# Layer stack: convolution, sparse, gated-linear and windowed attention, gated feed-forward

A Trainium2 kernel in Tile, and a series of changes to it. Each change is traced through the code, then its result is given.

The kernel runs a chain of blocks in phases. Each phase opens its own tile pools with a fixed number of slots per tag and a map from use to PSUM tag. In `nsa`, `tm_chunk` projects tokens on the tensor engine into PSUM, and `evac` functions on the scalar, vector and pool engines scale by `rt` and apply head norms and RoPE; transposes on the tensor engine then lead back into `kT` and `qT`. `attend` steps through score, transpose and output work for each unit; `fill` slips the matmuls of later projections between steps, and the `ev` table places the compression path at numbered steps. Compression multiplies windows of 32 tokens by `nsa_w1`, applies a GELU and builds short keys and values, which `cmp_probs` and `few_keys` fold into the same output bank. Tile orders all reads and writes of a tile and hands a slot on when its last reader is done.

## The inputs

The reference program's inputs, by name, type and shape:

~~~text
x: float32 [1, 256, 1024]
positions: int32 [256]
norm_mix: float32 [2, 1024]
norm_ffn: float32 [2, 1024]
ffn_w_in: float32 [2, 1024, 5632]
ffn_w_out: float32 [2, 2816, 1024]
conv_w_in: float32 [1, 1024, 2048]
conv_b_in: float32 [1, 2048]
conv_w_dw: float32 [1, 31, 1024]
conv_b_dw: float32 [1, 1024]
conv_ln_g: float32 [1, 1024]
conv_ln_b: float32 [1, 1024]
conv_w_out: float32 [1, 1024, 1024]
nsa_w_in: float32 [1, 1024, 2608]
nsa_q_gain: float32 [1, 64]
nsa_k_gain: float32 [1, 3, 64]
nsa_cmp_pos: float32 [1, 2, 32, 64]
nsa_cmp_w1: float32 [1, 2, 2048, 64]
nsa_cmp_b1: float32 [1, 2, 64]
nsa_cmp_w2: float32 [1, 2, 64, 64]
nsa_w_out: float32 [1, 1024, 1024]
s5_lam_re: float32 [0, 64, 64]
s5_lam_im: float32 [0, 64, 64]
s5_log_step: float32 [0, 64]
s5_b_re: float32 [0, 64, 64, 16]
s5_b_im: float32 [0, 64, 64, 16]
s5_c_re: float32 [0, 64, 16, 64]
s5_c_im: float32 [0, 64, 16, 64]
s5_d: float32 [0, 1024]
s5_w_glu: float32 [0, 1024, 2048]
s5_b_glu: float32 [0, 2048]
pool_w: float32 [0, 4, 256, 256]
pool_scale: float32 [0, 1024]
meta_tokens_2: float32 [16, 1024]
norm_gains_2: float32 [2, 6, 1024]
w_ffn_in_2: float32 [2, 2, 1024, 5632]
w_ffn_out_2: float32 [2, 2, 2816, 1024]
gla_w_in_2: float32 [1, 1024, 3088]
gla_w_gate_2: float32 [1, 16, 512]
gla_b_gate_2: float32 [1, 512]
gla_norm_2: float32 [1, 256]
gla_w_out_2: float32 [1, 1024, 1024]
kv_norm_2: float32 [1024]
w_kv_2: float32 [1024, 512]
swa_w_q_2: float32 [1, 1024, 1024]
swa_sinks_2: float32 [1, 16]
swa_w_out_2: float32 [1, 1024, 1024]
~~~

## The kernel

This version passes the check below. Parts that the changes do not touch are left out, as marked.

~~~python
import math
from contextlib import ExitStack, contextmanager, nullcontext
import numpy as np
import concourse.bacc as _bacc
import concourse.bass as bass
import concourse.tile as tile
from concourse import mybir
F32 = mybir.dt.float32
F32R = mybir.dt.float32r
BF16 = mybir.dt.bfloat16
I32 = mybir.dt.int32
AF = mybir.ActivationFunctionType
ALU = mybir.AluOpType
AX = mybir.AxisListType
PSUM = bass.MemoryType.PSUM
P = 128
D = 1024
KD = D // P
SEQ = 256
NM = 16
L2 = SEQ + NM
FF = 2816
MF = FF // P
UW = 2048
CW = 31
EPS = 1e-6
LN_EPS = 1e-5
NEG = -1e30
# ... lines 29 to 39 left out
def pairs(n):
    return [i // 2 + (i % 2) * (n // 2) for i in range(n)]
def cols(v):
    v = np.asarray(v)
    return np.moveaxis(v.reshape(v.shape[:-1] + (v.shape[-1] // P, P)), -1, 0)
# ... lines 45 to 103 left out
def shape_consts():
# ... lines 105 to 132 left out
    o["rep"] = np.tile(np.eye(16, dtype=f), (1, 4))
    o["trig"] = np.ascontiguousarray(np.broadcast_to(tab, (P, 16)))
    return o
TAPS = {
# ... lines 137 to 145 left out
BANKS = dict.fromkeys("abcd", 2)
COMMON = ("fg", "fs", "fu", "sq", "sqacc", "rv", "ry", "rq", "r", "rr", "rtok", "pv", "tl")
# ... lines 148 to 173 left out
    def all(self):
        for _ in range(KD):
            self.feed()
        return self
NSA_FILL = {-1: 28, 0: 20, 1: 16, 2: 16, 3: 16, 4: 8, 5: 8, 6: 8, 7: 8, 8: 8, 9: 8}
SWA_FILL = {-1: 24, 0: 8, 1: 8, 2: 9}
SWA_Q1 = 5
NDUM = 20
NWARM = 28
class B:
    def __init__(self, tc, nc, a, ctx):
        self.tc, self.nc, self.a = tc, nc, a
        pool = lambda **k: ctx.enter_context(tc.tile_pool(**k))
# ... lines 187 to 197 left out
    def name(self, s):
        self.n += 1
        return f"{s}_{self.n}"
    def t(self, pool, shape, dt=F32, tag=None, **k):
        return pool.tile(shape, dt, tag=tag, name=self.name(tag), **k)
    def small(self, tag, n=L2, dt=F32, **k):
        return self.t(self.sp if tag in COMMON else self.ph, [P, n], dt, tag, **k)
    def big(self, *shape, tag="big", dt=F32, parts=P):
        return self.t(self.bp, [P] + list(shape), dt, tag, bufs=self.nbig[tag])[:parts]
    @contextmanager
    def phase(self, name, psum, **nbig):
        with ExitStack() as ctx:
            pool = lambda **k: ctx.enter_context(self.tc.tile_pool(reuse_waits="tile", **k))
            self.nps, self.nbig = psum, nbig
            self.nth = {}
            self.bp = pool(name=name + "_big", bufs=1)
            self.ph = pool(name=name + "_ph", bufs=2)
            yield
    def ps(self, use="pm"):
        n = self.nth.get(use, 0)
        self.nth[use] = n + 1
        groups = self.nps[use]
        tag = groups[n % len(groups)]
        return self.t(self.pp, [P, 512], F32, "ps" + tag, bufs=BANKS[tag])
    def after(self, i):
        return nullcontext() if i is None else self.tc.issue_after(i.ins)
    def pe(self, fn, *a, **k):
# ... lines 225 to 228 left out
        return i
    def mm(self, *a, **k):
        return self.pe(self.nc.tensor.matmul, *a, **k)
    @contextmanager
# ... lines 233 to 367 left out
    def rsqrt(self, ps, T, eps, tag="r", half=1.0):
# ... lines 369 to 379 left out
        return r
    def pow_rsqrt(self, out, src, n, scale):
        nc = self.nc
        v = self.small("pv", 16)[:, :n]
        nc.vector.tensor_scalar(v, src, scale, EPS, op0=ALU.mult, op1=ALU.add)
        nc.gpsimd.tensor_tensor(out=out, in0=v, in1=self.mhalf[:, :n], op=ALU.pow)
    def residual(self, src, T, pre):
        nc = self.nc
        def done(m, ps):
            nc.vector.tensor_add(src[m], src[m], ps)
            pre.feed()
        return done
# ... lines 392 to 417 left out
    def ffn(self, pre, done):
        nc = self.nc
        T = pre.T
        r = pre.r
        hhi, hlo = [], []
        big = [None, None]
        st = {}
        def evac(m, ps):
            i, s = divmod(m, 2)
            if s == 0:
                g = self.small("fg", bufs=2)[:, :T]
                nc.vector.tensor_mul(g, ps, r)
                st["s"] = self.small("fs", bufs=2)[:, :T]
                nc.scalar.activation(st["s"], g, AF.Silu)
                nc.gpsimd.tensor_mul(st["s"], st["s"], r)
                return
            if i % 4 == 0:
                big[:] = [self.big(4, L2, dt=F32R) for _ in range(2)]
            u = self.small("fu", bufs=2)[:, :T]
            nc.vector.tensor_mul(u, ps, st["s"])
            hi, lo = big[0][:, i % 4, :T], big[1][:, i % 4, :T]
            self.split(hi, lo, u)
            hhi.append(hi)
            hlo.append(lo)
        self.linear(2 * MF, KD, T, pre.hi, pre.lo, evac)
        self.linear(KD, MF, T, hhi, hlo, done)
    def conv(self, src, done):
        nc = self.nc
        T = SEQ
        H = CW - 1
# ... lines 448 to 474 left out
        self.late_consts()
        def taps_dve(c, j0, j1, bias):
            u = us[c]
            acc = self.big(T, tag="cy")
# ... lines 479 to 485 left out
            return acc
        def taps_pool(c, j0, j1, bias):
            u = us[c]
            acc = self.big(T, tag="cy")
# ... lines 490 to 497 left out
            return acc
        def taps_pe(c, j0, j1, bias):
            ps = self.ps("tap")[:, :T]
            for j in range(j0, j1):
# ... lines 502 to 515 left out
        def evac(m, ps):
            c, s = divmod(m, 2)
            if s == 0:
                a = self.small("fu", bufs=2)[:, :T]
                nc.vector.tensor_mul(a, ps, r)
                st["a"] = a
                return
            g = self.small("fg", bufs=2)[:, :T]
            nc.vector.tensor_mul(g, ps, r)
            sg = self.small("fs", bufs=2)[:, :T]
            i = nc.scalar.activation(sg, g, AF.Sigmoid, bias=cc[:, 1, c:c + 1], scale=1.0)
            u = self.big(H + T, tag="u")
            nc.gpsimd.memset(u[:, :H], 0.0)
            nc.vector.scalar_tensor_tensor(u[:, H:], st["a"], cc[:, 0, c:c + 1], sg, op0=ALU.add, op1=ALU.mult)
            us.append(u)
            taps(c, ("dve", "pool"))
            if c == 0:
                return
            with self.after(i):
                for cj in todo[:-(-len(todo) // (KD - c))]:
                    dg = self.big(P, tag="dg")
                    nc.scalar.activation(dg, self.ident, AF.Copy, scale=wd[:, cj[0], cj[1]:cj[1] + 1])
                    diag[cj] = dg
                    todo.remove(cj)
# ... lines 540 to 582 left out
    def trig_tables(self):
        nc = self.nc
        v = nc.vector
        MG = float(1.5 * 2 ** 23)
        n = 16
        pf = self.small("tpf", 2, bufs=1)
        v.tensor_copy(pf, self.pos)
        ang = self.small("tang", n, bufs=1)
        a3 = ang.rearrange("p (t f) -> p t f", t=2)
        v.tensor_tensor(out=a3, in0=pf.unsqueeze(2).to_broadcast([P, 2, 8]),
                        in1=self.trig[:, None, :8].to_broadcast([P, 2, 8]), op=ALU.mult)
        pb = self.small("tpb", 2 * n, BF16, bufs=1)
        pp = self.small("tpp", 3 * n, bufs=1)
        rest = ang
        for i in range(2):
            v.tensor_copy(pb[:, i * n:(i + 1) * n], rest)
            v.tensor_copy(pp[:, i * n:(i + 1) * n], pb[:, i * n:(i + 1) * n])
            nxt = self.small(f"tr{i}", n, bufs=1)
            v.tensor_sub(nxt, rest, pp[:, i * n:(i + 1) * n])
            rest = nxt
        v.tensor_copy(pp[:, 2 * n:], rest)
        x = self.small("tx", 8 * 3 * n, bufs=1)
        for c in range(8):
            v.tensor_scalar(x[:, c * 3 * n:(c + 1) * 3 * n], pp, self.trig[:, 8 + c:9 + c], None, op0=ALU.mult)
        def frac(o, i):
            y = self.small("ty", 8 * 3 * n, bufs=1)[:, :i.shape[1]]
            v.tensor_scalar(y, i, MG, None, op0=ALU.add)
            v.tensor_scalar(y, y, -MG, None, op0=ALU.add)
            v.tensor_sub(o, i, y)
        frac(x, x)
        tot = self.small("ttot", n, bufs=1)
        v.tensor_reduce(tot, x.rearrange("p (c n) -> p n c", n=n), axis=AX.X, op=ALU.add)
        two = self.small("ttwo", 2 * n, bufs=1)
        v.tensor_copy(two[:, n:], tot)
        v.tensor_scalar(two[:, :n], tot, 0.25, None, op0=ALU.add)
        frac(two, two)
        v.tensor_scalar(two, two, 0.4999999, -0.4999999, op0=ALU.min, op1=ALU.max)
        cs = self.small("tcs", 2 * n, bufs=1)
        nc.scalar.activation(cs, two, AF.Sin, scale=2.0 * math.pi)
        out = self.t(self.cp, [P, 2, 2, 16], tag="rope")
        for tb in range(2):
            c, s = cs[:, tb * 8:tb * 8 + 8], cs[:, n + tb * 8:n + tb * 8 + 8]
            v.tensor_copy(out[:, tb, 0, :8], c)
            v.tensor_copy(out[:, tb, 0, 8:], c)
            v.tensor_scalar(out[:, tb, 1, :8], s, -1.0, None, op0=ALU.mult)
            v.tensor_copy(out[:, tb, 1, 8:], s)
        self.rope = [out[:, tb] for tb in range(2)]
    def apply_rope(self, eng, x, nh, tab):
        a = self.small("ra", 128)[:, :nh * 16].rearrange("p (h d) -> p h d", d=16)
        b = self.small("rb", 128)[:, :nh * 16].rearrange("p (h d) -> p h d", d=16)
        bc = lambda i, lo, n: tab[:, i:i + 1, lo:lo + n].to_broadcast([P, nh, n])
        eng.tensor_mul(a, x[:, :, :16], bc(0, 0, 16))
        eng.tensor_mul(b[:, :, :8], x[:, :, 8:16], bc(1, 0, 8))
        eng.tensor_mul(b[:, :, 8:], x[:, :, :8], bc(1, 8, 8))
        eng.tensor_add(x[:, :, :16], a, b)
    def tm_chunk(self, cols, xhi, xlo, evac, mid=None):
        ws = [self.unit() for _ in range(2)]
        rest = []
        for i, c in enumerate(cols):
            ps = self.ps()
            for kk in range(KD):
                hi, lo = ws[kk // 4]
                q = slice(kk % 4 * 512, kk % 4 * 512 + 512)
                xh, xl = xhi[kk][:, c:c + P], xlo[kk][:, c:c + P]
                for a, w in ((xh, hi), (xl, hi), (xh, lo)):
                    self.mm(ps, lhsT=a, rhs=w[:, q], start=(kk == 0 and a is xh and w is hi),
                            stop=(kk == KD - 1 and w is lo))
                    yield rest
                if i and kk == mid:
                    self.do(rest)
            rest += evac(i, ps)
    @staticmethod
    def go(chunk, n=None):
        rest = []
        while n is None or n > 0:
            r = next(chunk, None)
            if r is None:
                break
            rest = r
            n = n and n - 1
        return rest
    @staticmethod
    def do(rest):
        while rest:
            rest.pop(0)()
    def head_norm(self, x, nh, gain):
        nc = self.nc
        sq = self.small("hsq", 512, bufs=1)[:, :nh * 64].rearrange("p (h d) -> p h d", d=64)
        nc.scalar.activation(sq, x, AF.Square)
        ss = self.small("hss", 16)[:, :nh]
        nc.vector.tensor_reduce(ss, sq, axis=AX.X, op=ALU.add)
        f = self.small("hf", 16)[:, :nh]
        self.pow_rsqrt(f, ss, nh, 1.0 / 64)
        nc.vector.tensor_mul(x, x, f.unsqueeze(2).to_broadcast([P, nh, 64]))
        nc.vector.tensor_mul(x, x, gain[:, None, :].to_broadcast([P, nh, 64]))
    def transposes(self, ins, evac, width=P, use="tp"):
        nc = self.nc
        ps = self.ps(use)
        for i, s in enumerate(ins):
            n = s.shape[0]
            f = 1
            for d in s.shape[1:]:
                f *= d
            self.pe(nc.tensor.transpose, ps[:f, i * width:i * width + n], s, self.ident[:n, :n])
        evac(ps)
    def dup_T(self, x, evac, n=P):
        nc = self.nc
        d = self.small("kd", 512).rearrange("p (h s d) -> p h s d", s=2, d=64)
        nc.vector.tensor_copy(d[:, :, 0], x)
        nc.gpsimd.tensor_copy(d[:, :, 1], x)
        return lambda: self.transposes([d[:n, g].rearrange("p s d -> p (s d)") for g in range(4)], evac, width=n,
                                       use="misc")
    def q_block(self, ps, scale, gain, tab, dst):
        nc = self.nc
        q = self.small("qr", 512).rearrange("p (h d) -> p h d", d=64)
        nc.scalar.activation(q, ps.rearrange("p (h d) -> p h d", d=64), AF.Copy, scale=scale)
        if gain is not None:
            self.head_norm(q, 8, gain)
        self.apply_rope(nc.gpsimd, q, 8, tab)
        return [lambda: self.transposes(
            [q[:, 2 * j:2 * j + 2].rearrange("p h d -> p (h d)") for j in range(4)],
            lambda t: nc.vector.tensor_copy(dst, t.rearrange("p (g t) -> p g t", g=4)), use="misc")]
    @staticmethod
    def units(half):
        u = [(1, [[4 * g, 4 * g + 2], [4 * g + 1, 4 * g + 3]], g) for g in (2 * half, 2 * half + 1)]
        return u + [(0, [[8 * half + s + 2 * i for i in range(4)] for s in range(2)], None)]
    def attend(self, jobs, fill, events, finish):
        nc = self.nc
        seq = [(j, s) for j in range(len(jobs)) for s in range(2)]
        ps_, pTs, out, prev = {}, {}, {}, {}
        def scores(j, s):
            half, (tb, banks, g), qT, kT, v, masks, softmax, last = jobs[j]
            heads = banks[s]
            n, nk = len(heads), len(masks) * P
            ps = self.ps("sc")[:, :n * nk].rearrange("p (h n) -> p h n", n=nk)
            pr = slice(64 * s, 64 * s + 64)
            end = max(i for i, m in enumerate(masks) if m is not None)
            for i, h in enumerate(heads):
                self.mm(ps[:, i], lhsT=qT[pr, (h % 8) // 2, tb * P:(tb + 1) * P], rhs=kT(h // 4)[pr, :nk],
                        start=True, stop=False)
                for kb, m in enumerate(masks):
                    if m is not None:
                        self.mm(ps[:, i, kb * P:(kb + 1) * P], lhsT=self.identb, rhs=m, start=False, stop=(kb == end))
            p = self.big(n, nk, tag="p")
            softmax(ps, p, heads)
            ps_[j, s] = p
        def turn(j, s):
            p, g = ps_.pop((j, s)), jobs[j][1][2]
            pT = pTs[j, s] = self.big(2, 2 * P, tag="pT")
            def evac(t):
                t = t.rearrange("p (f t) -> p f t", f=2)
                if s:
                    nc.scalar.activation(pT, t, AF.Copy)
                else:
                    nc.vector.tensor_copy(pT, t)
            self.transposes([p[:, i, f * P:(f + 1) * P] if g is not None else p[:, 2 * f + i]
                             for f in range(2) for i in range(2)], evac)
        def outputs(j):
            half, (tb, banks, g), qT, kT, v, masks, softmax, last = jobs[j]
            first = (half, tb) not in out
            if first:
                out[half, tb] = self.ps("o").rearrange("p (j t) -> p j t", j=4)
            o = out[half, tb]
            for f in range(2):
                gg = 2 * half + f if g is None else g
                js = slice(2 * (gg % 2), 2 * (gg % 2) + 2)
                for s in range(2):
                    self.mm(o[64 * s:64 * s + 64, js].rearrange("p j t -> p (j t)"), lhsT=v(0 if g is None else f, gg),
                            rhs=pTs[j, s][:, f], start=(first and f == 0), stop=False)
            if last:
                finish(half, tb, o)
        LAG = 2
        for step in range(len(seq) + LAG + 1):
            if step < len(seq):
                scores(*seq[step])
            for e in events.get(step, ()):
                e()
            fill(step)
            if 0 <= step - LAG < len(seq):
                turn(*seq[step - LAG])
            i = step - LAG - 1
            if i >= 0 and i % 2:
                outputs(i // 2)
    def normalise(self, p, rc, pool):
        if pool:
            self.nc.gpsimd.tensor_mul(p, p, rc.unsqueeze(2).to_broadcast(list(p.shape)))
            return
        for i in range(p.shape[1]):
            self.nc.vector.tensor_scalar(p[:, i], p[:, i], rc[:, i:i + 1], None, op0=ALU.mult)
    def few_T(self, p):
        pT = self.small("cpT", 256)[:64].rearrange("p (g t) -> p g t", g=2)
        self.transposes([p[:, 4 * g:4 * g + 4].rearrange("p h n -> p (h n)") for g in range(2)],
                        lambda t: self.nc.scalar.activation(pT, t[:64, :256].rearrange("p (g t) -> p g t", g=2), AF.Copy))
        return pT
    def few_keys(self, o, pT, v, half):
        for j in range(4):
            vj = v[:, 2 * half + j // 2, 2 * (j % 2):2 * (j % 2) + 2]
            self.mm(o[:, j], lhsT=vj.rearrange("p i d -> p (i d)"), rhs=pT[:, j // 2], start=False, stop=(j == 3))
    def heads_done(self, o, st, half, tb):
        if tb:
            st[half] = [self.big(4, SEQ, tag="kT", dt=F32R) for _ in range(2)]
        hi, lo = [t[:, :, tb * P:(tb + 1) * P] for t in st[half]]
        self.split(hi, lo, o)
    def out_proj(self, st, done):
        hi, lo = [[st[k // 4][i][:, k % 4] for k in range(KD)] for i in range(2)]
        self.linear(KD, KD, SEQ, hi, lo, done)
    def nsa(self, pre, done):
        nc = self.nc
        cols = (0, P)
        T = pre.T
        G, R = 4, 4
        xhi, xlo = pre.hi, pre.lo
        rt = pre.r
        gain = lambda i: self.nsa_c[:, 32 + 64 * i:96 + 64 * i]
        posc = self.nsa_c[:, :32].rearrange("p (c l) -> p c l", c=2)
        w2 = self.nsa_w2
        kT, va = {}, {}
        def kv_evac(b):
            def f(tb, ps):
                k = self.small("kr", 256).rearrange("p (h d) -> p h d", d=64)
                nc.scalar.activation(k, ps[:, :256].rearrange("p (h d) -> p h d", d=64), AF.Copy,
                                     scale=rt[:, tb:tb + 1])
                v4 = ps[:, 256:].rearrange("p (h d) -> p h d", d=64)
                if b == 0:
                    v = self.small("vr", 256).rearrange("p (h d) -> p h d", d=64)
                else:
                    v = va[b][:, tb]
                nc.scalar.activation(v, v4, AF.Copy, scale=rt[:, tb:tb + 1])
                self.head_norm(k, 4, gain(1 + b))
                self.apply_rope(nc.gpsimd, k, 4, self.rope[tb])
                tok = slice(tb * P, (tb + 1) * P)
                if b:
                    return [self.dup_T(k, lambda t: nc.vector.tensor_copy(kT[b][:, :, tok],
                                                                          t.rearrange("p (g t) -> p g t", g=G)))]
                def put(c, copy):
                    def f(t):
                        t = t.rearrange("p (g t) -> p g t", g=G)
                        n = P - 16 * tb
                        copy(kT[0, c][:64, :, tb * P:tb * P + n], t[:64, :, :n])
                        n = 16 - 16 * tb
                        copy(kT[0, c][64:, :, tb * P - 16 + n:tb * P + P - 16], t[64:, :, n:])
                    return f
                return [self.dup_T(v, put(1, lambda o, i: nc.scalar.activation(o, i, AF.Copy))),
                        self.dup_T(k, put(0, nc.vector.tensor_copy))]
            return f
        def kv(b):
            if b == 0:
                for c in range(2):
                    kT[0, c] = self.big(G, T, tag="kT")
                    nc.gpsimd.tensor_copy(kT[0, c][:, :, T - 16:], posc[:, c, None, :].to_broadcast([P, G, 16]))
            else:
                kT[b] = self.big(G, T, tag="kT")
                va[b] = self.big(2, G, 64, tag="va")
            return self.tm_chunk(cols, xhi, xlo, kv_evac(b), None if b else KD - 3)
        qT = [self.big(4, T, tag="qT") for _ in range(2)]
        def proj_q(half):
            def evac(i, ps):
                tb = 1 - i
                return self.q_block(ps, rt[:, tb:tb + 1], gain(0), self.rope[tb], qT[half][:, :, tb * P:(tb + 1) * P])
            return self.tm_chunk(cols[::-1], xhi, xlo, evac)
        gate = []
        def gates():
            wg = self.big(KD * 48, tag="pT")
            wghi, wglo = self.big(KD * 48, tag="p", dt=F32R), self.big(KD * 48, tag="p", dt=F32R)
            nc.sync.dma_start(wg, self.a["nsa_wg"])
            self.split(wghi, wglo, wg)
            ps = self.ps("misc")[:48, :T]
            for k in range(KD):
                q = slice(k * 48, k * 48 + 48)
                self.mm(ps, lhsT=wghi[:, q], rhs=xhi[k], start=(k == 0), stop=False)
                self.mm(ps, lhsT=wghi[:, q], rhs=xlo[k], start=False, stop=False)
                self.mm(ps, lhsT=wglo[:, q], rhs=xhi[k], start=False, stop=(k == KD - 1))
            raw = self.big(T, tag="p", parts=48)
            nc.vector.tensor_copy(raw, ps)
            def evac(t):
                for tb in range(2):
                    gt = self.small("gate", 48)
                    nc.scalar.activation(gt, t[:, 48 * tb:48 * tb + 48], AF.Sigmoid, scale=rt[:, tb:tb + 1])
                    gate.append(gt)
            return lambda: self.transposes([raw[:, c:c + P] for c in cols], evac, width=48, use="misc")
        cmpd = {}
        def compress_1():
            w1 = self.t(self.wp, [P, UW], tag="raw")
            nc.sync.dma_start(w1, self.a["nsa_w1"])
            cmpd["w"] = w1.rearrange("p (c l e) -> p c l e", c=2, l=16)
        def compress_2(c):
            ps = self.ps("misc")[:64, :64]
            x = kT[0, c].rearrange("p g (n l) -> p g n l", l=16)
            for l in range(16):
                self.mm(ps, lhsT=cmpd["w"][:, c, l], rhs=x[:, :, :, l], start=(l == 0), stop=(l == 15))
            bias = self.small("cb", 1)[:64]
            nc.vector.tensor_add(bias, ps[:, 15:16], w2[:, 192 + c:193 + c])
            hd = cmpd["h", c] = self.small("hid", 60)[:64]
            nc.scalar.activation(hd.rearrange("p (g n) -> p g n", g=G), ps.rearrange("p (g n) -> p g n", g=G)[:, :, :15],
                                 AF.Gelu_apprx_tanh, bias=bias, scale=1.0)
            if c == 0:
                return
            hr = cmpd["r"] = self.small("hr", 256, bufs=1)[:64].rearrange("p (g i n) -> p g i n", g=G, i=R)
            nc.gpsimd.memset(hr, 0.0)
            h4 = hd.rearrange("p (g n) -> p g n", g=G)
            for i in range(R):
                nc.gpsimd.tensor_copy(hr[:, :, i, :15], h4)
        def compress_3():
            kc = cmpd["k"] = self.small("kc", 128, bufs=1).rearrange("p (g s n) -> p g s n", g=G, s=2)
            nc.gpsimd.memset(kc, 0.0)
            ps = self.ps("misc")[:, :60]
            self.mm(ps, lhsT=w2[:, :P], rhs=cmpd["h", 0], start=True, stop=True)
            for s in range(2):
                pr = slice(64 * s, 64 * s + 64)
                nc.vector.tensor_copy(kc[pr, :, s, :15], ps[pr].rearrange("p (g n) -> p g n", g=G))
            ps = self.ps("misc")[:64, :256]
            for g in range(G):
                self.mm(ps[:, g * 64:(g + 1) * 64], lhsT=cmpd["r"][:, g].rearrange("p i n -> p (i n)"),
                        rhs=w2[:, P:P + 64], start=True, stop=True)
            vbd = cmpd["v"] = self.big(G, R, 64, tag="kT", parts=64)
            hm = self.headmask.rearrange("p (i d) -> p i d", i=R)
            for g in range(G):
                nc.vector.tensor_mul(vbd[:, g], ps[:, None, g * 64:(g + 1) * 64].to_broadcast([64, R, 64]), hm)
        def cmp_probs(half, tb):
            kc = cmpd["k"]
            tok = slice(tb * P, (tb + 1) * P)
            ps = self.ps("misc")[:, :128].rearrange("p (h n) -> p h n", n=16)
            for i in range(4):
                self.mm(ps[:, 2 * i:2 * i + 2].rearrange("p h n -> p (h n)"), lhsT=qT[half][:, i, tok],
                                 rhs=kc[:, 2 * half + i // 2].rearrange("p s n -> p (s n)"), start=True, stop=True)
            s = self.small("cs", 128).rearrange("p (h n) -> p h n", n=16)
            mk = self.cmpmask[:, None, tb * 16:tb * 16 + 16].to_broadcast([P, 8, 16])
            ng = self.cmpmask[:, None, 32 + tb * 16:48 + tb * 16].to_broadcast([P, 8, 16])
            nc.vector.tensor_add(s, ps, ng)
            mx = self.small("cm", 8)
            nc.vector.tensor_reduce(mx, s, axis=AX.X, op=ALU.max)
            nc.gpsimd.tensor_sub(s, s, mx.unsqueeze(2).to_broadcast([P, 8, 16]))
            nc.scalar.activation(s, s, AF.Exp, scale=0.125)
            sm = self.small("cm", 8)
            nc.vector.tensor_reduce(sm, s, axis=AX.X, op=ALU.add)
            nc.vector.reciprocal(sm, sm)
            nc.vector.tensor_mul(sm, sm, gate[tb][:, 8 * half:8 * half + 8])
            nc.gpsimd.tensor_mul(s, s, mk)
            nc.gpsimd.tensor_mul(s, s, sm.unsqueeze(2).to_broadcast([P, 8, 16]))
            cmpd[half, tb] = s
        def few(half, tb):
            cmpd[half, tb] = self.few_T(cmpd[half, tb])
        def softmax(b, tb):
            def f(ps, p, heads):
                n = len(heads)
                m = self.small("am", 4, bufs=6)[:, :n]
                nc.vector.tensor_reduce(m, ps, axis=AX.X, op=ALU.max)
                nc.vector.tensor_scalar(m, m, -0.125, None, op0=ALU.mult)
                rc = self.small("arc", 4, bufs=4)[:, :n]
                for i in range(n):
                    nc.scalar.activation(p[:, i], ps[:, i], AF.Exp, bias=m[:, i:i + 1], scale=0.125,
                                         accum_out=rc[:, i:i + 1])
                nc.vector.reciprocal(rc, rc)
                hs = slice(heads[0], heads[-1] + 1, 2)
                nc.vector.tensor_mul(rc, rc, gate[tb][:, 16 * b:16 * b + 16][:, hs])
                self.normalise(p, rc, heads[0] % 2)
            return f
        def job(b, half, u):
            return (half, u, qT[half], lambda g: kT[b][:, g], lambda kb, g: va[b][:, kb, g],
                    [None] * u[0] + [self.masks[:, :P]], softmax(b, u[0]), b == 2 and (u[0] == 0 or u[2] == 2 * half + 1))
        st = {}
        def finish(half, tb, o):
            self.few_keys(o, cmpd[half, tb], cmpd["v"], half)
            self.heads_done(o, st, half, tb)
        chunks = {}
        def fill(step):
            left = NSA_FILL.get(step, 0)
            while left:
                c = next((c for c in ("kv0", "kv2", "q1") if c not in chunks or chunks[c][1] < 48), None)
                if c is None:
                    return
                if c not in chunks:
                    chunks[c] = [proj_q(1) if c == "q1" else kv(int(c[2])), 0, None]
                n = min(left, 48 - chunks[c][1])
                chunks[c][2] = self.go(chunks[c][0], n + (chunks[c][1] + n == 48))
                chunks[c][1] += n
                left -= n
        rest = lambda c: self.do(chunks[c][2])
        with self.pinned():
            r1 = self.go(kv(1))
            r2 = self.go(proj_q(0))
            self.do(r1)
            fill(-1)
            r3 = gates()
            self.do(r2)
            r3()
            ev = {3: [lambda: rest("kv0"), compress_1], 5: [lambda: rest("kv2"), lambda: compress_2(0), lambda: compress_2(1)],
                  7: [compress_3], 8: [lambda: cmp_probs(0, 1)], 9: [lambda: cmp_probs(0, 0)],
                  11: [lambda: rest("q1"), lambda: few(0, 1)], 12: [lambda: few(0, 0)],
                  13: [lambda: cmp_probs(1, 1)], 14: [lambda: cmp_probs(1, 0)],
                  18: [lambda: few(1, 1)], 19: [lambda: few(1, 0)]}
            self.attend([job(b, half, u) for half in range(2) for b in (1, 2) for u in self.units(half)], fill, ev, finish)
        self.out_proj(st, done)
    def gla(self, pre, done):
        nc = self.nc
        H = 4
        T = pre.T
        xhi, xlo = pre.hi, pre.lo
        r = pre.r
        bg, gh = self.gla_c[:, :4], self.gla_c[:, 4:6]
        blocks = (16, 16 + P)
        whi, wlo = self.unit((P, KD * P), self.a["gla_lr"])
        ps = self.ps()[:, :T]
        for k in range(KD):
            q = slice(k * P, k * P + P)
            nc.tensor.matmul(ps, lhsT=whi[:, q], rhs=xhi[k], start=(k == 0), stop=False)
            nc.tensor.matmul(ps, lhsT=whi[:, q], rhs=xlo[k], start=False, stop=False)
# ... lines 990 to 994 left out
            def f(m, ps):
                g = self.small("fg", bufs=2)[:, :T]
                nc.vector.tensor_mul(g, ps, r)
                nc.scalar.activation(sr[(m + off) // 4][:, (m + off) % 4], g, AF.Silu)
            return f
        bc = self.big(H, L2)
        E = [self.big(H, L2) for _ in range(3)]
# ... lines 1002 to 1004 left out
        for h in range(H):
            ps = self.ps("gx")[:, :T]
            nc.tensor.matmul(ps, lhsT=self.gla_wg[:, h * P:h * P + P], rhs=lr, start=True, stop=True)
            nc.scalar.activation(ls[:, h], ps, AF.Abs, bias=bg[:, h:h + 1], scale=1.0)
            nc.vector.tensor_scalar(bc[:, h], ps, bg[:, h:h + 1], 0.0, op0=ALU.add, op1=ALU.min)
        nc.scalar.activation(ls, ls, AF.Exp, scale=-1.0)
        nc.scalar.activation(ls, ls, AF.Ln, bias=1.0, scale=1.0)
        for h in range(H):
            nc.vector.tensor_sub(ls[:, h], bc[:, h], ls[:, h])
            nc.vector.tensor_tensor_scan(bc[:, h], self.reset[:, :T], ls[:, h], 0.0, op0=ALU.mult, op1=ALU.add)
            nc.gpsimd.tensor_sub(dd[:, h, :16], bc[:, h, 15:16].to_broadcast([P, 16]), bc[:, h, :16])
            b3 = bc[:, h, 16:].rearrange("p (c t) -> p c t", t=64)
            nc.gpsimd.tensor_sub(dd[:, h, 16:].rearrange("p (c t) -> p c t", t=64),
                                 b3[:, :, 63:64].to_broadcast([P, 4, 64]), b3)
            for i, (s_, sc) in enumerate(((bc, 1 / 16), (bc, -1 / 16), (dd, 1 / 16))):
                nc.scalar.activation(E[i][:, h], s_[:, h], AF.Exp, scale=sc)
            nc.gpsimd.tensor_copy(dec[:, h, :1], E[0][:, h, 15:16])
            nc.gpsimd.tensor_copy(dec[:, h, 1:], E[0][:, h, 16:].rearrange("p (c t) -> p c t", t=64)[:, :, 63])
# ... lines 1023 to 1026 left out
            def evac(m, ps):
                if m < 2:
                    v = self.small(f"gv{m}")
                    nc.vector.tensor_mul(v, ps, r)
                    st[f"v{m}"] = v
                elif m == 2:
                    st["q"] = self.small("gq")
                    nc.vector.scalar_tensor_tensor(st["q"], ps, float(128 ** -0.5), E[0][:, h], op0=ALU.mult, op1=ALU.mult)
                else:
                    st["ke"] = self.small("gke")
                    nc.vector.tensor_mul(st["ke"], ps, E[2][:, h])
                    st["k"] = self.small("gk")
                    nc.vector.tensor_mul(st["k"], ps, E[1][:, h])
            self.linear(4, KD, T, xhi, xlo, evac)
        def head(h, st):
# ... lines 1042 to 1063 left out
            S = [None]
# ... lines 1065 to 1122 left out
    def shared_kv(self, pre):
        nc = self.nc
        G, R = 4, 4
# ... lines 1126 to 1134 left out
        def evac(i, ps):
            n = P if i < 2 else 16
            k = self.small("kr", 256).rearrange("p (h d) -> p h d", d=64)
            p4 = ps.rearrange("p (s h d) -> p s h d", s=2, d=64)
            nc.scalar.activation(k, p4[:, 0], AF.Copy, scale=rt[:, i:i + 1])
            dst = v[:, i] if i < 2 else vm
            nc.scalar.activation(dst, p4[:n, 1], AF.Copy, scale=rt[:n, i:i + 1])
            self.apply_rope(nc.gpsimd, k, G, rope[:, i])
            def put(t):
                t = t[:, :G * n].rearrange("p (g n) -> p g n", g=G)
                if i < 2:
                    nc.vector.tensor_copy(kT[:, :, i], t)
                    return
                for s in range(2):
                    pr = slice(64 * s, 64 * s + 64)
                    nc.vector.tensor_copy(kM[pr, :, s], t[pr])
            self.dup_T(k, put, n)()
            if i == 2:
                pr = self.ps("misc")[:64, :256]
                nc.tensor.matmul(pr, lhsT=self.rep, rhs=vm.rearrange("p g d -> p (g d)"), start=True, stop=True)
                hm = self.headmask.rearrange("p (i d) -> p i d", i=R)
                for g in range(G):
                    nc.vector.tensor_mul(vM[:, g], pr[:, None, g * 64:(g + 1) * 64].to_broadcast([64, R, 64]), hm)
            return []
        self.go(self.tm_chunk(pre.cols, pre.hi, pre.lo, evac))
    def swa(self, pre, done):
        nc = self.nc
        G, R = 4, 4
        cols = (0, P)
        T = pre.T
# ... lines 1165 to 1180 left out
        def softmax(half, tb):
            def f(ps, p, heads):
                s, mm = sm[half, tb]
                n = len(heads)
                hs = slice(heads[0], heads[-1] + 1, 2)
                h8 = slice(heads[0] - 8 * half, heads[-1] + 1 - 8 * half, 2)
                m = self.small("am", 4, bufs=6)[:, :n]
                nc.vector.tensor_reduce(m, ps, axis=AX.X, op=ALU.max)
                nc.vector.scalar_tensor_tensor(m, m, 0.125, mm[:, h8], op0=ALU.mult, op1=ALU.max)
                nm = self.small("anm", 4, bufs=6)[:, :n]
                nc.vector.tensor_scalar(nm, m, -1.0, None, op0=ALU.mult)
                rc = self.small("arc", 4, bufs=4)[:, :n]
                for i in range(n):
                    nc.scalar.activation(p[:, i], ps[:, i], AF.Exp, bias=nm[:, i:i + 1], scale=0.125,
                                         accum_out=rc[:, i:i + 1])
                e = self.small("cs", 68, bufs=4)[:, :n * 17].rearrange("p (h n) -> p h n", n=17)
                nc.gpsimd.tensor_add(e[:, :, :16], s[:, h8], nm.unsqueeze(2).to_broadcast([P, n, 16]))
                nc.gpsimd.tensor_sub(e[:, :, 16], self.sinks[:, hs], m)
                nc.scalar.activation(e, e, AF.Exp)
                es = self.small("aes", 4, bufs=4)[:, :n]
                nc.vector.tensor_reduce(es, e, axis=AX.X, op=ALU.add)
                nc.vector.tensor_add(rc, rc, es)
                nc.vector.reciprocal(rc, rc)
                self.normalise(p, rc, heads[0] % 2)
                if (half, tb) not in pm:
                    pm[half, tb] = self.small("pm", 128, bufs=4).rearrange("p (h n) -> p h n", n=16)
                nc.gpsimd.tensor_mul(pm[half, tb][:, h8], e[:, :, :16], rc.unsqueeze(2).to_broadcast([P, n, 16]))
            return f
        def job(half, u):
            tb = u[0]
            return (half, u, qT[half], lambda g: kT[:, g].rearrange("p b t -> p (b t)"), lambda kb, g: v[:, kb, g],
                    [self.masks[:, P:]] * tb + [self.masks[:, :P]], softmax(half, tb), tb == 0 or u[2] == 2 * half + 1)
        def few(half, tb):
            pm[half, tb] = self.few_T(pm[half, tb])
# ... lines 1215 to 1217 left out
        def proj_q(half):
            def evac(i, ps):
                tb = 1 - i
                return self.q_block(ps, rt[:, tb:tb + 1], None, rope[:, tb], qT[half][:, :, tb * P:(tb + 1) * P])
            return self.tm_chunk(cols[::-1], pre.hi, pre.lo, evac)
        q1 = {}
        def fill(step):
            n = SWA_FILL.get(step, 0)
            if n:
                q1["rest"] = self.go(q1["c"], n)
        with self.pinned():
            r = self.go(proj_q(0))
            q1["c"] = proj_q(1)
            fill(-1)
            self.do(r)
            for tb in (1, 0):
                meta_scores(0, tb)
            ev = {SWA_Q1: [lambda: self.do(q1["rest"]), lambda: meta_scores(1, 1), lambda: meta_scores(1, 0)],
                  6: [lambda: few(0, 1)], 8: [lambda: few(0, 0)], 12: [lambda: few(1, 1)], 14: [lambda: few(1, 0)]}
            self.attend([job(half, u) for half in range(2) for u in self.units(half)], fill, ev, finish)
        self.out_proj(st, done)
    def all(self, ctx):
        nc = self.nc
        lin = dict(pm="aabbcc", aux="d")
        att = dict(pm="b", tp="c", sc="a", o="d", aux="d", misc="c")
        with self.phase("conv", dict(pm="aabb", tap="c", aux="d"), u=8, cy=11, pr=4, dg=41, chi=8, clo=8):
            self.consts()
            src = [h[:, NM:] for h in self.h]
            full = self.h
            p1 = Pre(self, src, 2, SEQ)
            self.conv(src, self.residual(src, SEQ, p1))
        with self.phase("f0", lin, big=12):
            self.trig_tables()
            p2 = Pre(self, src, 1, SEQ, (0, P))
            self.ffn(p1, self.residual(src, SEQ, p2))
        with self.phase("nsa", att, kT=6, va=2, qT=2, p=4, pT=4):
            p3 = Pre(self, src, 3, SEQ)
            self.nsa(p2, self.residual(src, SEQ, p3))
        with self.phase("f1", lin, big=12):
            p4 = Pre(self, full, 4, L2)
            self.ffn(p3, self.residual(src, SEQ, p4))
        with self.phase("m0a", lin, big=12, y=2):
            p5 = Pre(self, full, 6, L2)
            self.ffn(p4, self.postnorm(full, 5, L2, 0.5, lambda k: p5.feed()))
        with self.phase("gla", dict(pm="b", gx="aacc", aux="d"), big=9, y=2):
            p6 = Pre(self, full, 8, L2)
            self.gla(p5, self.postnorm(full, 7, L2, 1.0, lambda k: p6.feed()))
        with self.phase("m0b", lin, big=12, y=2):
            p7 = Pre(self, full, 16, L2, (16, 16 + P, 0))
            self.ffn(p6, self.postnorm(full, 9, L2, 0.5, lambda k: p7.feed()))
        self.kvp = ctx.enter_context(self.tc.tile_pool(name="skv", bufs=1, reuse_waits="tile"))
        with self.phase("kv", dict(pm="bbd", misc="a", aux="c")):
            self.shared_kv(p7)
            p8 = Pre(self, src, 10, SEQ).all()
        with self.phase("m1a", lin, big=12, y=2):
            p9 = Pre(self, src, 12, SEQ, (0, P))
            self.ffn(p8, self.postnorm(src, 11, SEQ, 0.5, lambda k: p9.feed()))
        with self.phase("swa", att, qT=2, kT=4, p=6, pT=4, y=2):
            p10 = Pre(self, src, 14, SEQ)
            self.swa(p9, self.postnorm(src, 13, SEQ, 1.0, lambda k: p10.feed()))
        def finish(k):
            (nc.sync if k % 2 else nc.scalar).dma_start(self.a["out"][k], src[k])
        with self.phase("m1b", lin, big=12, y=2):
            self.ffn(p10, self.postnorm(src, 15, SEQ, 0.5, finish))
def build(tc, nc, a):
    with ExitStack() as ctx:
        B(tc, nc, a, ctx).all(ctx)
def kernel(**inputs):
# ... lines 1286 to 1288 left out
    a = {n: nc.dram_tensor(n, v.shape, mybir.dt.from_np(v.dtype), kind="ExternalInput").ap() for n, v in arrays.items()}
    a["out"] = nc.dram_tensor("out", (KD, P, SEQ), F32, kind="ExternalOutput").ap()
    with tile.TileContext(nc, schedule_with_timeline_sim=True) as tc:
        build(tc, nc, a)
    r = run_bass_kernel_spmd(nc, [arrays], core_ids=[0])
# ... lines 1294 to 1296 left out
~~~

## The check

Each version is built for the chip and then run in the instruction-level simulator with its race detector on. The run must end, and the outputs must be finite and agree with the reference within bounds. A version can fail by a data race (a PSUM bank conflict among them), a semaphore race, a deadlock, NaN or inf, wrong values, a read of memory that it has not written, or a refusal by the build. The simulator fills memory that was never written with NaN and refuses most reads of bytes that still belong to an earlier tile. Tile gives a tile its slot at its first write; tiles of one tag take their slots in the order in which the code first writes them, while other ready work may be reordered; a deadlock over slots is found when the kernel is built.

## Change 1, to the kernel above

~~~diff
--- before.py
+++ after.py
@@ -817,9 +817,8 @@
                 def put(c, copy):
                     def f(t):
                         t = t.rearrange("p (g t) -> p g t", g=G)
-                        n = P - 16 * tb
-                        copy(kT[0, c][:64, :, tb * P:tb * P + n], t[:64, :, :n])
-                        n = 16 - 16 * tb
+                        copy(kT[0, c][:64, :, tok], t[:64])
+                        n = 0 if tb else 16
                         copy(kT[0, c][64:, :, tb * P - 16 + n:tb * P + P - 16], t[64:, :, n:])
                     return f
                 return [self.dup_T(v, put(1, lambda o, i: nc.scalar.activation(o, i, AF.Copy))),
~~~

In the compression path of `nsa`, `put` now copies all 128 token columns of each block into the lower 64 partitions of `kT[0, c]`, and the upper-half offset is written as `0 if tb else 16`. Two things are to be checked: whether the last 16 columns of `kT[0, c]` still hold `posc` on all partitions when `compress_2` reads them, and whether the upper-half copy keeps its column ranges.

`kv(0)` writes `posc` into columns 240 to 255 of both `kT[0, c]` tiles, on all 128 partitions. The `put` of block 1 runs later, from `rest("kv0")` in event 3, and `compress_2` reads in event 5. For `tb` = 1, `tok` is columns 128 to 255, so `copy(kT[0, c][:64, :, tok], t[:64])` covers columns 240 to 255 too. It is traced after the `posc` write to the same bytes, so it lands second: partitions 0 to 63 of those columns end with tokens 240 to 255.

The upper half is unchanged. For `tb` = 0, `n` is 16 and columns 0 to 111 take tokens 16 to 127; for `tb` = 1, `n` is 0 and columns 112 to 239 take all 128 tokens.

In `compress_2`, window 15 is columns 240 to 255. `ps[:, 15:16]`, window 15 of group 0, is added to `w2` as `bias` for all 60 hidden columns. Half of its contraction rows now hold token data instead of `posc`, so both hidden tiles, and the compressed keys and values made from them, are wrong.

Verdict: it gives wrong values.

Result: the version gave wrong values.

~~~text
output 0 (1, 256, 1024): relative error 4.757e-01 (under 2e-2 is asked for); farthest at (0, 125, 561): -2.8843626976013184 for 4.170379161834717
~~~

## Change 2, to the kernel above

~~~diff
--- before.py
+++ after.py
@@ -692,13 +692,21 @@
         nc.gpsimd.tensor_copy(d[:, :, 1], x)
         return lambda: self.transposes([d[:n, g].rearrange("p s d -> p (s d)") for g in range(4)], evac, width=n,
                                        use="misc")
-    def q_block(self, ps, scale, gain, tab, dst):
+    def q_block(self, ps, scale, gain, tab, dst, f=None):
         nc = self.nc
         q = self.small("qr", 512).rearrange("p (h d) -> p h d", d=64)
         nc.scalar.activation(q, ps.rearrange("p (h d) -> p h d", d=64), AF.Copy, scale=scale)
         if gain is not None:
-            self.head_norm(q, 8, gain)
+            sq = self.small("hsq", 512, bufs=1).rearrange("p (h d) -> p h d", d=64)
+            nc.scalar.activation(sq, q, AF.Square)
+            nc.vector.tensor_mul(q, q, gain[:, None, :].to_broadcast([P, 8, 64]))
         self.apply_rope(nc.gpsimd, q, 8, tab)
+        if gain is not None:
+            ss = self.small("hss", 16)[:, :8]
+            nc.vector.tensor_reduce(ss, sq, axis=AX.X, op=ALU.add)
+            nc.vector.tensor_scalar(ss, ss, 64 * EPS, None, op0=ALU.add)
+            nc.gpsimd.tensor_tensor(out=f[0], in0=ss, in1=self.mhalf[:, :8], op=ALU.pow)
+            nc.gpsimd.tensor_scalar(f[1], f[0], -1.0, None, op0=ALU.mult)
         return [lambda: self.transposes(
             [q[:, 2 * j:2 * j + 2].rearrange("p h d -> p (h d)") for j in range(4)],
             lambda t: nc.vector.tensor_copy(dst, t.rearrange("p (g t) -> p g t", g=4)), use="misc")]
@@ -835,10 +843,13 @@
                 va[b] = self.big(2, G, 64, tag="va")
             return self.tm_chunk(cols, xhi, xlo, kv_evac(b), None if b else KD - 3)
         qT = [self.big(4, T, tag="qT") for _ in range(2)]
+        qf = {}
         def proj_q(half):
             def evac(i, ps):
                 tb = 1 - i
-                return self.q_block(ps, rt[:, tb:tb + 1], gain(0), self.rope[tb], qT[half][:, :, tb * P:(tb + 1) * P])
+                qf[half, tb] = [self.small("qf", 8, bufs=8) for _ in range(2)]
+                return self.q_block(ps, rt[:, tb:tb + 1], gain(0), self.rope[tb], qT[half][:, :, tb * P:(tb + 1) * P],
+                                    qf[half, tb])
             return self.tm_chunk(cols[::-1], xhi, xlo, evac)
         gate = []
         def gates():
@@ -853,11 +864,16 @@
                 self.mm(ps, lhsT=wghi[:, q], rhs=xlo[k], start=False, stop=False)
                 self.mm(ps, lhsT=wglo[:, q], rhs=xhi[k], start=False, stop=(k == KD - 1))
             raw = self.big(T, tag="p", parts=48)
+            nrt = self.small("nrt", 2, bufs=1)
+            nc.vector.tensor_scalar(nrt, rt, -1.0, None, op0=ALU.mult)
             nc.vector.tensor_copy(raw, ps)
             def evac(t):
                 for tb in range(2):
                     gt = self.small("gate", 48)
-                    nc.scalar.activation(gt, t[:, 48 * tb:48 * tb + 48], AF.Sigmoid, scale=rt[:, tb:tb + 1])
+                    nc.vector.tensor_scalar(gt, t[:, 48 * tb:48 * tb + 48], nrt[:, tb:tb + 1], 80.0, op0=ALU.mult, op1=ALU.min)
+                    nc.scalar.activation(gt, gt, AF.Exp)
+                    nc.vector.tensor_scalar(gt, gt, 1.0, None, op0=ALU.add)
+                    nc.vector.reciprocal(gt, gt)
                     gate.append(gt)
             return lambda: self.transposes([raw[:, c:c + P] for c in cols], evac, width=48, use="misc")
         cmpd = {}
@@ -873,8 +889,16 @@
             bias = self.small("cb", 1)[:64]
             nc.vector.tensor_add(bias, ps[:, 15:16], w2[:, 192 + c:193 + c])
             hd = cmpd["h", c] = self.small("hid", 60)[:64]
-            nc.scalar.activation(hd.rearrange("p (g n) -> p g n", g=G), ps.rearrange("p (g n) -> p g n", g=G)[:, :, :15],
-                                 AF.Gelu_apprx_tanh, bias=bias, scale=1.0)
+            x, y = hd.rearrange("p (g n) -> p g n", g=G), self.small("gel", 60)[:64]
+            nc.vector.tensor_scalar(x, ps.rearrange("p (g n) -> p g n", g=G)[:, :, :15], bias, None, op0=ALU.add)
+            nc.vector.tensor_mul(y, hd, hd)
+            nc.vector.tensor_scalar(y, y, 0.044715, 1.0, op0=ALU.mult, op1=ALU.add)
+            nc.vector.tensor_mul(y, y, hd)
+            nc.vector.tensor_scalar(y, y, -2.0 * math.sqrt(2.0 / math.pi), 80.0, op0=ALU.mult, op1=ALU.min)
+            nc.scalar.activation(y, y, AF.Exp)
+            nc.vector.tensor_scalar(y, y, 1.0, None, op0=ALU.add)
+            nc.vector.reciprocal(y, y)
+            nc.vector.tensor_mul(hd, hd, y)
             if c == 0:
                 return
             hr = cmpd["r"] = self.small("hr", 256, bufs=1)[:64].rearrange("p (g i n) -> p g i n", g=G, i=R)
@@ -908,11 +932,12 @@
             s = self.small("cs", 128).rearrange("p (h n) -> p h n", n=16)
             mk = self.cmpmask[:, None, tb * 16:tb * 16 + 16].to_broadcast([P, 8, 16])
             ng = self.cmpmask[:, None, 32 + tb * 16:48 + tb * 16].to_broadcast([P, 8, 16])
-            nc.vector.tensor_add(s, ps, ng)
+            nc.vector.tensor_mul(s, ps, qf[half, tb][0].unsqueeze(2).to_broadcast([P, 8, 16]))
+            nc.vector.tensor_add(s, s, ng)
             mx = self.small("cm", 8)
             nc.vector.tensor_reduce(mx, s, axis=AX.X, op=ALU.max)
             nc.gpsimd.tensor_sub(s, s, mx.unsqueeze(2).to_broadcast([P, 8, 16]))
-            nc.scalar.activation(s, s, AF.Exp, scale=0.125)
+            nc.scalar.activation(s, s, AF.Exp)
             sm = self.small("cm", 8)
             nc.vector.tensor_reduce(sm, s, axis=AX.X, op=ALU.add)
             nc.vector.reciprocal(sm, sm)
@@ -925,12 +950,14 @@
         def softmax(b, tb):
             def f(ps, p, heads):
                 n = len(heads)
+                h8 = [h % 8 for h in heads]
+                up, down = qf[heads[0] // 8, tb]
                 m = self.small("am", 4, bufs=6)[:, :n]
                 nc.vector.tensor_reduce(m, ps, axis=AX.X, op=ALU.max)
-                nc.vector.tensor_scalar(m, m, -0.125, None, op0=ALU.mult)
+                nc.vector.tensor_mul(m, m, down[:, h8[0]:h8[-1] + 1:2])
                 rc = self.small("arc", 4, bufs=4)[:, :n]
-                for i in range(n):
-                    nc.scalar.activation(p[:, i], ps[:, i], AF.Exp, bias=m[:, i:i + 1], scale=0.125,
+                for i, h in enumerate(h8):
+                    nc.scalar.activation(p[:, i], ps[:, i], AF.Exp, bias=m[:, i:i + 1], scale=up[:, h:h + 1],
                                          accum_out=rc[:, i:i + 1])
                 nc.vector.reciprocal(rc, rc)
                 hs = slice(heads[0], heads[-1] + 1, 2)
~~~

The query RMS factor moves out of `q` into `qf`, applied in `cmp_probs` and `softmax`, while the gate sigmoid and compression GELU are rebuilt from a clamped `Exp`. Two things are to be checked: whether every use of the unnormalised scores applies the `qf` factor, one eighth included, exactly once, and whether `hsq` and the eight `qf` slots keep their contents until the last read.

`q_block` stores in `f[0]` the power -0.5 of `ss` + 64·EPS, which is one eighth of (`ss`/64 + EPS)^-0.5, and its negative in `f[1]`. The factor is one number per token and head, so it commutes with the gain, with RoPE and with the score matmul. Scores are read in two places. `cmp_probs` multiplies `ps` by `qf[half, tb][0]`, and its `Exp` has no 0.125. `softmax` multiplies the maximum by `down` and uses `up[:, h:h + 1]` as scale; `h8` is the head within its half, matching the 8 columns. Each use applies the factor once.

`hsq` has one slot. Within one `q_block` call, `Square` writes it and the `tensor_reduce` after RoPE reads it, with no other `hsq` tile between, so the next first write waits only for that read. `qf` has 2 halves × 2 blocks × 2 tiles = 8 tiles in 8 slots, so none is reused.

The bound of 80 keeps both exponentials at or under e^80, about 5.5e34, and x·sigmoid(2u) is the tanh GELU.

Verdict: it passes the check.

Result: the version passed the check.

## Change 3, on top of change 2

~~~diff
--- before.py
+++ after.py
@@ -932,8 +932,7 @@
             s = self.small("cs", 128).rearrange("p (h n) -> p h n", n=16)
             mk = self.cmpmask[:, None, tb * 16:tb * 16 + 16].to_broadcast([P, 8, 16])
             ng = self.cmpmask[:, None, 32 + tb * 16:48 + tb * 16].to_broadcast([P, 8, 16])
-            nc.vector.tensor_mul(s, ps, qf[half, tb][0].unsqueeze(2).to_broadcast([P, 8, 16]))
-            nc.vector.tensor_add(s, s, ng)
+            nc.vector.tensor_add(s, ps, ng)
             mx = self.small("cm", 8)
             nc.vector.tensor_reduce(mx, s, axis=AX.X, op=ALU.max)
             nc.gpsimd.tensor_sub(s, s, mx.unsqueeze(2).to_broadcast([P, 8, 16]))
~~~

In `cmp_probs` the multiplication of the compressed scores by `qf[half, tb][0]` is removed, and `ng` is added directly to the scores in `ps`. Two things are to be checked: whether the scores in `s` carry the query norm and the one-eighth scale by the time `Exp` reads them, and whether `ng` still suppresses masked positions against scores of that size.

In the version it starts from, `q_block` squares `q` into `sq` but multiplies `q` only by the gain; the norm goes to `f[0]`, the power -0.5 of `ss` + 64·EPS. `qT` therefore holds queries without their norm, and `ps` in `cmp_probs` is raw query times `kc`. After the diff, `s` is `ps` plus `ng`, then minus its row maximum, and `nc.scalar.activation(s, s, AF.Exp)` has no scale. Nothing between `ps` and `Exp` applies `qf`, and no 0.125 remains. Each logit is too large by sqrt(`ss` + 64·EPS), which is 8 for a head of unit mean square and differs by token and head.

`ng` is added with the same weight as before and ahead of the maximum, and `mk` still multiplies after `Exp`, so the masking steps are untouched.

`softmax` does use `qf`, so the other two branches keep their weights. The compressed branch turns far too sharp: its probabilities pass through `few_T` into `few_keys`, which adds them into the same `o`. The sums are finite, but the attention output is wrong.

Verdict: it gives wrong values.

Result: the version gave wrong values.

~~~text
output 0 (1, 256, 1024): relative error 6.346e-02 (under 2e-2 is asked for); farthest at (0, 243, 618): -0.29248952865600586 for 1.1899150609970093
~~~

## Change 4, on top of change 2

~~~diff
--- before.py
+++ after.py
@@ -864,16 +864,11 @@
                 self.mm(ps, lhsT=wghi[:, q], rhs=xlo[k], start=False, stop=False)
                 self.mm(ps, lhsT=wglo[:, q], rhs=xhi[k], start=False, stop=(k == KD - 1))
             raw = self.big(T, tag="p", parts=48)
-            nrt = self.small("nrt", 2, bufs=1)
-            nc.vector.tensor_scalar(nrt, rt, -1.0, None, op0=ALU.mult)
             nc.vector.tensor_copy(raw, ps)
             def evac(t):
                 for tb in range(2):
                     gt = self.small("gate", 48)
-                    nc.vector.tensor_scalar(gt, t[:, 48 * tb:48 * tb + 48], nrt[:, tb:tb + 1], 80.0, op0=ALU.mult, op1=ALU.min)
-                    nc.scalar.activation(gt, gt, AF.Exp)
-                    nc.vector.tensor_scalar(gt, gt, 1.0, None, op0=ALU.add)
-                    nc.vector.reciprocal(gt, gt)
+                    nc.scalar.activation(gt, t[:, 48 * tb:48 * tb + 48], AF.Sigmoid, scale=rt[:, tb:tb + 1])
                     gate.append(gt)
             return lambda: self.transposes([raw[:, c:c + P] for c in cols], evac, width=48, use="misc")
         cmpd = {}
~~~

The gate evaluation in `gates` returns to a single `Sigmoid` activation scaled by `rt`, and `nrt` with its clamped `Exp`, add and reciprocal is removed. Two things are to be checked: whether `gt` receives the same gate values from `t` with `rt` as the per-partition scale, and whether no remaining instruction depends on `nrt` or on the removed steps.

`raw` holds 48 gate rows by 256 tokens. `transposes` with `width=48` puts 128 tokens on the partitions, block `tb` in columns 48·tb to 48·tb + 47 of `t`. The activation reads that slice with `scale=rt[:, tb:tb + 1]`, so partition p gets sigmoid(rt·t) for its own token. The removed steps formed 1/(1 + exp(min(-rt·t, 80))), the same function, differing in exact arithmetic only where the gate is already under e^-80. The Trainium skill, page "ScalarE: Activation LUTs", states that scale is applied before the lookup and that a back-end pass loads the table an activation needs, so `Sigmoid` among `Exp` calls is safe.

`nrt` had one writer, the `tensor_scalar` from `rt`, and one reader, the removed multiplication; both leave together. `raw` is still filled by `tensor_copy(raw, ps)`. `gate` receives two tiles in two slots, read by `cmp_probs` and `softmax` as before, and their single writer is now the activation. The GELU in `compress_2` keeps its bound of 80, so its `Exp` stays finite.

Verdict: it passes the check.

Result: the version passed the check.

## Change 5, on top of change 2

~~~diff
--- before.py
+++ after.py
@@ -937,7 +937,7 @@
             mx = self.small("cm", 8)
             nc.vector.tensor_reduce(mx, s, axis=AX.X, op=ALU.max)
             nc.gpsimd.tensor_sub(s, s, mx.unsqueeze(2).to_broadcast([P, 8, 16]))
-            nc.scalar.activation(s, s, AF.Exp)
+            nc.scalar.activation(s, s, AF.Exp, scale=0.125)
             sm = self.small("cm", 8)
             nc.vector.tensor_reduce(sm, s, axis=AX.X, op=ALU.add)
             nc.vector.reciprocal(sm, sm)
@@ -950,14 +950,12 @@
         def softmax(b, tb):
             def f(ps, p, heads):
                 n = len(heads)
-                h8 = [h % 8 for h in heads]
-                up, down = qf[heads[0] // 8, tb]
                 m = self.small("am", 4, bufs=6)[:, :n]
                 nc.vector.tensor_reduce(m, ps, axis=AX.X, op=ALU.max)
-                nc.vector.tensor_mul(m, m, down[:, h8[0]:h8[-1] + 1:2])
+                nc.vector.tensor_scalar(m, m, -0.125, None, op0=ALU.mult)
                 rc = self.small("arc", 4, bufs=4)[:, :n]
-                for i, h in enumerate(h8):
-                    nc.scalar.activation(p[:, i], ps[:, i], AF.Exp, bias=m[:, i:i + 1], scale=up[:, h:h + 1],
+                for i in range(n):
+                    nc.scalar.activation(p[:, i], ps[:, i], AF.Exp, bias=m[:, i:i + 1], scale=0.125,
                                          accum_out=rc[:, i:i + 1])
                 nc.vector.reciprocal(rc, rc)
                 hs = slice(heads[0], heads[-1] + 1, 2)
~~~

`softmax` returns to the constants -0.125 and 0.125 instead of the `qf` factors, and the `Exp` in `cmp_probs` gains a scale of 0.125. Two things are to be checked: whether the scores that `softmax` reads carry the query norm without `qf`, and whether the logits in `cmp_probs` are scaled by one eighth exactly once.

In the version it starts from, `q_block` multiplies `q` by the gain but not by its norm, and puts the power -0.5 of `ss` + 64·EPS into `qf`. `qT` is unnormalised, so `ps` in `softmax` is raw query times normalised key. The diff makes the bias -0.125 times the maximum and the scale 0.125, and drops `up` and `down`. Each logit then lacks (`ss`/64 + EPS)^-0.5, a number that differs by token and head. The weights stay finite, since the maximum is still subtracted, but they are sharpened or flattened by the query's own size. This holds for both `b` = 1 and `b` = 2.

In `cmp_probs`, `s` is `ps` times `qf[half, tb][0]`, which already contains one eighth, because (`ss` + 64·EPS)^-0.5 is one eighth of the norm factor. `Exp` with `scale=0.125` divides again, giving 1/64 in all: a second fault that flattens the compressed branch.

`softmax` runs first, from `scores` in step 0, while `cmp_probs` starts in event 8. Both feed `o`, so the attention output is wrong.

Verdict: it gives wrong values.

Result: the version gave wrong values.

~~~text
output 0 (1, 256, 1024): relative error 1.701e-01 (under 2e-2 is asked for); farthest at (0, 199, 221): 0.6046457290649414 for -2.4060606956481934
~~~
